# A change to a kernel

A Trainium2 kernel in raw Bass. Each change is traced through the code before it is run; then its result is given, and at the end why.

## The inputs

From the reference program:

~~~python
D_MODEL = 1024
BATCH = 1
SEQ = 512
DEPTH = 1
ATTN_HEADS = 8
HEAD_DIM = 64
ATTN_WIDTH = ATTN_HEADS * HEAD_DIM
CONV_WIDTH = D_MODEL - ATTN_WIDTH
CONV_KERNEL = 31
D_FF = 2816
FFN_KERNEL = 3
BLOCK_Q = 128
IN_WIDTH = 3 * ATTN_WIDTH + 2 * CONV_WIDTH
EPS = 1e-6
MIX_WIDTH = D_MODEL
HG_HEADS = 4
HG_DK = 128
HG_DV = 128
HG_KEY_WIDTH = HG_HEADS * HG_DK
HG_VAL_WIDTH = HG_HEADS * HG_DV
HG_CHUNK = 64
ATT_HEADS = 8
ATT_KV_HEADS = 2
ATT_GROUP = ATT_HEADS // ATT_KV_HEADS
ATT_HD = 64
ATT_Q_WIDTH = ATT_HEADS * ATT_HD
ATT_KV_WIDTH = ATT_KV_HEADS * ATT_HD
WINDOW = 128
ATT_BLOCK = 128
HG_COLS = 2 * HG_KEY_WIDTH + 2 * HG_VAL_WIDTH
ATT_COLS = ATT_Q_WIDTH + 2 * ATT_KV_WIDTH
IN_COLS = HG_COLS + ATT_COLS
CONV_W = 3
_drawn_inputs = setup_inputs
def setup_inputs(seed=0):
    out = dict(first_inputs(seed))
    for name, value in second_inputs(seed + 1).items():
        if name != "x":
            out[name + "_2"] = value
    return out
def setup_inputs(seed=0):
    import zlib
    import numpy as np
    out = dict(_drawn_inputs(seed))
    spreads = {}
    factors = {'norm1_g': 3.983,
     'q_norm_g': 8.0,
     'k_norm_g': 8.0,
     'conv_dw_b': 4.268,
     'conv_ln_g': 5.813,
     'conv_ln_b': 8.0,
     'norm2_g': 4.181,
     'ffn_dw_b': 8.0,
     'norm_mix_w_2': 3.323,
     'b_attn_2': 47.008,
     'hg_norm_w_2': 18.988,
     'sinks_2': 64.0,
     'norm_ffn_w_2': 12.406,
     'conv_b_2': 17.893,
     'final_norm_w_2': 22.957}
    for name, (base, spread) in spreads.items():
        noise = np.random.default_rng([zlib.crc32(name.encode()), seed]).standard_normal(out[name].shape)
        drawn = base * np.exp(spread * noise) if base else spread * noise
        out[name] = __import__('jax').numpy.asarray(drawn.astype(out[name].dtype))
    for name, factor in factors.items():
        out[name] = (out[name] * factor).astype(out[name].dtype)
    return out
~~~

## The kernel

This version passes the check below. Parts that the changes do not touch are left out, as marked.

~~~python
from contextlib import ExitStack
import concourse.bass as bass
from concourse import mybir
ALU = mybir.AluOpType
ACT = mybir.ActivationFunctionType
F32 = mybir.dt.float32
F32R = mybir.dt.float32r
I32 = mybir.dt.int32
AX = mybir.AxisListType
P = 128
SEQ = 512
TT = SEQ // P
DM = 1024
KD = DM // P
DFF = 2816
KF = DFF // P
NUP = KF // 2
EPS = 1e-6
# ... lines 19 to 22 left out
U_IN, U_OUT, U_UP, U_DOWN = 0, 20, 28, 72
U_IN2, U_OUT2, U_UP2, U_DOWN2, U_END = 94, 116, 124, 168, 190
C_N1, C_N2, C_NM, C_NF = 0, 8, 16, 24
# ... lines 26 to 32 stand in the diff
GC = 27
FILL = (1, 3, 5, 7, 12, 17, 22, 27)
# ... lines 35 to 45 left out
):
    with ExitStack() as ctx:
        def sb(name, shape, dt=F32, stack=ctx):
            return stack.enter_context(nc.sbuf_tensor(name, shape, dt))
        def sem(name):
            return ctx.enter_context(nc.semaphore(name))
        xT = sb("xT", [P, KD, SEQ])
        h_hi = sb("h_hi", [P, KD, SEQ], F32R)
        h_lo = sb("h_lo", [P, KD, SEQ], F32R)
        w_raw = sb("w_raw", [P, 2, 2 * DM])
        w_hi = sb("w_hi", [P, 4, DM], F32R)
        w_lo = sb("w_lo", [P, 4, DM], F32R)
        ident = sb("ident", [P, P])
        ones = sb("ones", [P, P])
        par = sb("par", [P, 4, P])
        small = sb("small", [P, 64])
        stat, rstd, ss0, mhalf = (small[:, 4 * n:4 * n + 4] for n in range(4))
# ... lines 63 to 67 left out
        with ExitStack() as early:
# ... lines 69 to 73 left out
            selT = sb("selT", [16, 8, P], stack=early)
# ... lines 75 to 79 left out
            ntri_f = sb("ntri_f", [P, P], stack=early)
            ntri = sb("ntri", [P, P], F32R, stack=early)
# ... lines 82 to 88 stand in the diff
            zl = sb("zl", [P, 3, ZW], stack=early)
            sp_hi = sb("sp_hi", [P, 2, ZW], F32R, stack=early)
# ... lines 91 to 121 left out
        ps = ctx.enter_context(nc.psum_tensor("ps", [P, 8, SEQ], F32))
        s_raw = [sem(f"s_raw{n}") for n in range(2)]
        s_hi = sem("s_hi")
        s_lo = sem("s_lo")
        s_used = sem("s_used")
# ... lines 127 to 133 stand in the diff
        s_xT = sem("s_xT")
        s_ss0 = sem("s_ss0")
# ... lines 136 to 139 left out
        s_var = sem("s_var")
        s_rstd = sem("s_rstd")
        s_diag = sem("s_diag")
        s_rb = sem("s_rb")
        s_rbs = sem("s_rbs")
        s_scaled = sem("s_scaled")
        s_ht = sem("s_ht")
        s_hhi = sem("s_hhi")
        s_hlo = sem("s_hlo")
# ... lines 149 to 230 left out
        def chunks(t):
            return t.rearrange("p (c n) -> p c n", n=P)
# ... lines 233 to 235 left out
        def unit_raw(u, down):
            pair = w_raw[:, (u // 2) % 2, :]
            if down:
                return pair.rearrange("p (c n) -> p c n", c=2)[:, u % 2, :]
            return pair.rearrange("p (k c n) -> p k c n", k=KD, c=2)[:, :, u % 2, :]
        def unit_view(t, u, down):
            w = t[:, u % 4, :]
            return w if down else w.rearrange("p (k n) -> p k n", k=KD)
# ... lines 244 to 247 left out
        def _(sp):
            def pair(p, src, at=None, first=False):
                slot = p % 2 if at is None else at
                if not first:
                    sp.wait_ge(s_lo, 2 * p - 2)
                sp.dma_start(w_raw[:, slot, :].rearrange("p (k n) -> p k n", n=src.shape[-1]),
                             src).then_inc(s_raw[slot], 16)
            def cols(w, c0):
# ... lines 256 to 270 stand in the diff
                row(0, r0, a.rearrange("l (c p) -> (l c) p", p=P))
            for r0, a in ((C_QG, q_norm_g), (C_KG, k_norm_g)):
                row(0, r0, a, 0)
                row(0, r0, a, 64)
# ... lines 275 to 282 stand in the diff
                with sp.Fori(0, NUP) as i:
                    pair(u0 // 2 + 2 * i, cols(gate, 256 * i), at=(u0 // 2) % 2)
                    pair(u0 // 2 + 1 + 2 * i, cols(val, v0 + 256 * i), at=(u0 // 2 + 1) % 2)
            def down(w, u0):
                pair(u0 // 2, rows(w, 0))
                with sp.Fori(0, 5) as i:
                    pair(u0 // 2 + 1 + 2 * i, rows(w, 4 * i + 2), at=(u0 // 2 + 1) % 2)
# ... lines 290 to 298 left out
            for n, (t, half, bank) in enumerate(OUT_TILES):
                sp.wait_ge(s_fin2 if n % 2 else s_fin, n // 2 + 1)
                sp.dma_start(out[0, t * P:(t + 1) * P, 512 * half:512 * (half + 1)],
                             obuf[:, n, :]).then_inc(s_st, 16)
            sp.wait_ge(s_st, 16 * 8)
        @block.gpsimd
        def _(pool):
            pool.memset(ident[:], 0.0).then_inc(s_const, 1)
            pool.memset(ones[:], 1.0).then_inc(s_const, 1)
            pool.memset(mhalf[:], -0.5).then_inc(s_const, 1)
            pool.wait_ge(s_const, 3)
# ... lines 310 to 332 stand in the diff
                pool.wait_ge(s_hi, at + 4 * i + 1)
                down = is_down(at)
                pool.tensor_tensor(unit_view(w_lo, at, down), unit_raw(at, down),
                                   unit_view(w_hi, at, down).bitcast(F32), ALU.subtract).then_inc(s_lo, 1)
            def rests(u0, n):
                if n >= 8:
                    with pool.Fori(0, n // 4) as i:
                        for c in range(4):
                            rest(u0 + c, i)
                    u0, n = u0 + 4 * (n // 4), n % 4
                for c in range(n):
                    rest(u0 + c)
# ... lines 345 to 353 stand in the diff
            def step(ins):
# ... lines 355 to 359 left out
            step(pool.tensor_tensor(total, cy[:, 0, :], cy[:, 1, :], ALU.add))
# ... lines 361 to 363 left out
            for c in range(CT):
                pool.tensor_tensor(cy[:, c, :], cy[:, c, :], row, ALU.subtract).then_inc(s_ln, 1)
# ... lines 366 to 368 left out
            for c in range(1, CT):
# ... lines 370 to 376 stand in the diff
            for c in range(CT):
                pool.wait_ge(s_mhi, 2 + c + 1)
                pool.tensor_tensor(h_lo[:, CT + c, :], cy[:, c, :], h_hi[:, CT + c, :].bitcast(F32),
                                   ALU.subtract).then_inc(s_clo, 1)
            def add_squares(n, m):
# ... lines 382 to 384 left out
                pool.tensor_tensor(htmp[:, 0, :], htmp[:, 0, :], sq[:, m % 2, :], ALU.add).then_inc(s_acc, 1)
            def projected(n, u0):
                for m in range(KD - 1):
                    rests(u0 + m, 1)
# ... lines 389 to 402 stand in the diff
            def link(ins):
# ... lines 404 to 407 left out
            for lv in range(7):
# ... lines 409 to 412 left out
                link(pool.affine_select(out=upper, in_=upper, compare_op=ALU.is_ge, fill=0, base=0,
                                        pattern=[[-2 * m, n], [0, m]], channel_multiplier=1))
                link(pool.affine_select(out=upper, in_=upper, compare_op=ALU.is_ge, fill=0, base=m - 1,
                                        pattern=[[2 * m, n], [0, m]], channel_multiplier=-1))
# ... lines 417 to 419 left out
            link(pool.affine_select(out=band[:, 0:P], in_=band[:, 0:P], compare_op=ALU.is_gt, fill=NEG, base=0,
                                    pattern=[[1, P]], channel_multiplier=-1))
            link(pool.affine_select(out=band[:, P:], in_=band[:, P:], compare_op=ALU.is_ge, fill=NEG, base=0,
                                    pattern=[[-1, P]], channel_multiplier=1))
            assert steps[1] == GC
            rests(U_IN2 + 6, 12)
            def times_queries(i):
                j, m = i // 8, 1 << (i % 8 - 1)
                pool.wait_ge(s_e, 7 * j + i % 8)
                up = halves(ee[:, i % 3, :], m)[:, :, 1, :]
# ... lines 430 to 451 stand in the diff
                act.add_instruction(mybir.InstLoadActFuncSet(name=nc.get_next_instruction_name(),
                                                             act_func_set_id=n, ins=[], outs=[]))
            def lead(at, i=0):
                act.wait_ge(s_raw[(at // 2) % 2], 16 * (at // 4 + 1) + 16 * i)
                if at >= 4:
                    act.wait_ge(s_used, at + 4 * i - 3)
# ... lines 458 to 479 stand in the diff
                    act.wait_ge(s_used, u + 1)
                    if c < 2:
                        act.activation(cy[:, 2 * i + c, :], ps[:, c, :], ACT.Sigmoid).then_inc(s_take, 1)
# ... lines 483 to 490 stand in the diff
                lead(u + 4)
                act.wait_ge(s_take, u + 1)
                act.activation(sqk[:, u - 8, :], qk[:, u - 8, :], ACT.Square).then_inc(s_qsq, 1)
            def value(t):
                if t < TT - 1:
# ... lines 496 to 498 left out
                act.activation(vtok[:, t, :], ps[:, t, :], ACT.Copy).then_inc(s_vc, 1)
# ... lines 500 to 505 left out
            act.activation(nvar[:, 1, :], nvar[:, 1, :], ACT.Exp, scale=-0.5).then_inc(s_qr, 1)
# ... lines 507 to 510 left out
            for s in range(AH + 3):
                if s >= 3 and (s - 3) % 2 == 1:
                    j = (s - 3) // 2
                    act.wait_ge(s_pv, 2 * j + 2)
                    act.activation(h_hi[:, j, :], ps[:, 6, :], ACT.Copy).then_inc(s_mhi, 1)
                if s == 2:
# ... lines 517 to 523 stand in the diff
                    act.wait_ge(s_z, s + 1)
# ... lines 525 to 528 left out
                    act.activation(z, z, ACT.Exp, scale=-1.0).then_inc(s_ab, 1)
# ... lines 530 to 534 left out
                if s == 7:
                    for c in range(CT):
                        act.wait_ge(s_ly, c + 1)
                        act.activation(cy[:, c, :], cy[:, c, :], ACT.Silu, scale=par[:, 0, C_LG + c:C_LG + c + 1],
                                       bias=par[:, 0, C_LB + c:C_LB + c + 1]).then_inc(s_ls, 1)
# ... lines 540 to 550 left out
            def projected(n, u0, gcol):
                for m in range(KD - 1):
                    lead(u0 + m)
                    squares(n, m)
                gain_hi(n, gcol)
                squares(n, KD - 1)
                lead(u0 + KD - 1)
            projected(1, U_OUT + 4, C_N2)
            def ffn(lay, u0, wcol, bcol):
                def quad(i, leads, wait=True):
                    j0 = KF * lay + 2 * i
                    def tap0(c):
                        act.activation(cv[:, c, :], ps[:, c, :], ACT.Identity,
                                       scale=par[:, 1 + lay, bass.ds(2 * KF + 2 * i + c, 1)],
# ... lines 565 to 637 left out
            def exponentials(n):
# ... lines 639 to 641 left out
                for a in range(4):
                    act.activation(p[:, a, lo:], p[:, a, lo:], ACT.Exp, bias=w[:, 1, a:a + 1],
                                   accum_out=w[:, 3, a:a + 1]).then_inc(s_pe, 1)
# ... lines 645 to 691 left out
            for i in range(32):
# ... lines 693 to 702 left out
                if i in FILL:
                    t = FILL.index(i)
                    if t < 3:
                        act.wait_ge(s_vh, t + 1)
                        act.activation(vh[:, t, :], ps[:, t, :], ACT.Copy).then_inc(s_take2, 1)
                    elif t == 3:
                        act.wait_ge(s_used, U_IN2 + 18)
                        act.activation(vh[:, t, :], ps[:, t, :], ACT.Copy).then_inc(s_take2, 1)
# ... lines 711 to 720 left out
            for j in range(4):
                act.wait_ge(s_g2, j + 1)
                act.activation(h_hi[:, j, :], kk[:, j, :], ACT.Copy).then_inc(s_g2hi, 1)
            projected(3, U_OUT2 + 4, C_NF)
# ... lines 725 to 731 stand in the diff
                act.activation(obuf[:, n, :], ps[:, bank, :], ACT.Copy, scale=rstd[:, t:t + 1]).then_inc(s_fin2, 1)
        @block.vector
        def _(dve):
            counts = {}
            def link(ins, s, base=0):
# ... lines 737 to 754 stand in the diff
                dve.tensor_tensor(diag[:], ident[:, None, :].to_broadcast([P, TT, P]),
                                  rstd[:, :, None].to_broadcast([P, TT, P]), ALU.mult).then_inc(s_diag, 1)
            def variance(src, div):
                dve.tensor_scalar(stat[:], src, 1.0 / div, EPS, ALU.mult, ALU.add).then_inc(s_var, 1)
            def normalize(n, rb_n, gcol, bank):
                def rest(k):
                    dve.wait_ge(s_hhi, KD * n + k + 1)
                    dve.tensor_tensor(h_lo[:, k, :], htmp[:, k % 2, :], h_hi[:, k, :].bitcast(F32),
                                      ALU.subtract).then_inc(s_hlo, 1)
                dve.wait_ge(s_rb, rb_n)
                for k in range(KD):
                    if k >= 2:
                        dve.wait_ge(s_hlo, KD * n + k - 1)
                    dve.scalar_tensor_tensor(htmp[:, k % 2, :], xT[:, k, :], par[:, 0, gcol + k:gcol + k + 1],
                                             ps[:, bank, :], ALU.mult, ALU.mult).then_inc(s_ht, 1)
                    if k >= 1:
                        rest(k - 1)
                rest(KD - 1)
            def gain_lo(n, gcol):
                for k in range(KD):
# ... lines 775 to 785 stand in the diff
                    j = 2 * i + c
# ... lines 787 to 790 left out
                for c in range(2):
                    j = 2 * i + c
                    dve.tensor_scalar(cy[:, j, :], glu[:, j, 0:SEQ], par[:, 3, j:j + 1],
                                      par[:, 0, C_CB + j:C_CB + j + 1], ALU.mult, ALU.add).then_inc(s_tap, 1)
# ... lines 795 to 816 left out
            for s in range(AH + 3):
                if s >= 3 and (s - 3) % 2 == 1:
                    j = (s - 3) // 2
                    dve.wait_ge(s_mhi, j + 1 + (CT if j >= 2 else 0))
                    dve.tensor_tensor(h_lo[:, j, :], ps[:, 6, :], h_hi[:, j, :].bitcast(F32),
                                      ALU.subtract).then_inc(s_mlo, 1)
# ... lines 823 to 825 left out
                if s < AH:
                    z = zl[:, s % 3, :]
                    dve.wait_ge(s_l, s + 1)
                    link(dve.scalar_tensor_tensor(z, zps(s), 0.0, z, ALU.max, ALU.add), s_sp)
                    if s >= 2:
                        dve.wait_ge(s_tail, s - 1)
                    link(dve.tensor_copy(sp_hi[:, s % 2, :], z), s_sp)
# ... lines 833 to 839 stand in the diff
            def norm(n, rb_n, gcol):
                dve.wait_ge(s_stat, STATS[n] + 3)
                variance(ps[:, 4, 0:TT], DM)
                if gcol is not None:
                    spread(rb_n)
                    normalize(n, rb_n, gcol, 5)
            def norm_later(n, rb_n, gcol, lay):
                gain_lo(n, gcol)
                dve.wait_ge(s_stat, STATS[n] + 3)
                variance(ps[:, 4, 0:TT], DM)
                spread(rb_n)
                if lay:
                    dve.wait_ge(s_scaled, 4 * NUP)
                dve.wait_ge(s_rb, rb_n)
                dve.tensor_copy(rbs[:], ps[:, 5, :]).then_inc(s_rbs, 1)
# ... lines 855 to 861 stand in the diff
                    def scaled(c):
                        dve.wait_ge(s_used, (U_UP2 if lay else U_UP) + 4 * i + c + 1)
                        dve.tensor_tensor(ps[:, c, :], ps[:, c, :], rbs[:], ALU.mult).then_inc(s_scaled, 1)
                    for c in range(2):
                        w = 1 + lay
                        scaled(c)
                        dve.wait_ge(s_t0, j0 + c + 1)
                        dve.scalar_tensor_tensor(cv[:, c, 1:], ps[:, c, 0:SEQ - 1],
                                                 par[:, w, bass.ds(KF + 2 * i + c, 1)], cv[:, c, 1:],
                                                 ALU.mult, ALU.add).then_inc(s_tp, 1)
                        dve.wait_ge(s_tp, j0 + c + 1)
                        dve.scalar_tensor_tensor(cv[:, c, 2:], ps[:, c, 0:SEQ - 2],
                                                 par[:, w, bass.ds(2 * i + c, 1)], cv[:, c, 2:],
                                                 ALU.mult, ALU.add).then_inc(s_conv, 1)
                    for c in range(2):
                        scaled(2 + c)
                        dve.wait_ge(s_silu, j0 + c + 1)
                        dve.wait_ge(s_scaled, 2 * j0 + 3 + c)
                        dve.tensor_tensor(cv[:, c, :], cv[:, c, :], ps[:, 2 + c, :], ALU.mult).then_inc(s_gv, 1)
                    for c in range(2):
                        dve.wait_ge(s_ahi, j0 + c + 1)
                        dve.tensor_tensor(a_lo[:, bass.ds(2 * i + c, 1), :].rearrange("p a n -> p (a n)"),
                                          cv[:, c, :],
                                          a_hi[:, bass.ds(2 * i + c, 1), :].rearrange("p a n -> p (a n)").bitcast(F32),
                                          ALU.subtract).then_inc(s_alo, 1)
                with dve.Fori(0, NUP) as i:
                    quad(i)
            def down(lay, end):
                for m in range(KD - 1):
                    residual(m, (m + 4) % 8, s_out, (KD - 1) * lay + m + 1)
# ... lines 892 to 900 stand in the diff
            def o_lo(n):
                b, g = n // 2, n % 2
                dve.wait_ge(s_ohi, n + 1)
                dve.tensor_tensor(m_lo[:, 2 * g:2 * g + 2, b * P:(b + 1) * P],
                                  ps[:, 6, 0:2 * P].rearrange("p (j q) -> p j q", j=2),
                                  m_hi[:, 2 * g:2 * g + 2, b * P:(b + 1) * P].bitcast(F32),
                                  ALU.subtract).then_inc(s_olo, 1)
# ... lines 908 to 1004 left out
            def after(i):
                j, lv = i // 8, i % 8
                if lv == 4:
# ... lines 1008 to 1016 stand in the diff
            for i in range(34):
# ... lines 1018 to 1036 left out
            def gated_lo(j):
                dve.wait_ge(s_g2hi, j + 1)
                dve.tensor_tensor(h_lo[:, j, :], kk[:, j, :], h_hi[:, j, :].bitcast(F32),
                                  ALU.subtract).then_inc(s_g2lo, 1)
# ... lines 1041 to 1046 left out
            after(31)
            gated(3)
# ... lines 1049 to 1059 stand in the diff
                dve.tensor_scalar(obuf[:, n, :], ps[:, bank, :], rstd[:, t:t + 1], None,
                                  ALU.mult).then_inc(s_fin, 1)
        @block.tensor
        def _(pe):
            def unit_mms(bank, at, k, first, last, hi=h_hi, lo=h_lo, used=False):
                whi, wlo = (unit_view(w, at, False)[:, k, :] for w in (w_hi, w_lo))
                pe.matmul(ps[:, bank, :], whi, hi[:, k, :], start=first, stop=False, skip_group_check=True)
                pe.matmul(ps[:, bank, :], whi, lo[:, k, :], start=False, stop=False, skip_group_check=True)
                mm = pe.matmul(ps[:, bank, :], wlo, hi[:, k, :], start=False, stop=last, skip_group_check=True)
                if used:
                    mm.then_inc(s_used, 1)
            def unit(at, bank, i=0, order=range(KD)):
                pe.wait_ge(s_lo, at + 4 * i + 1)
                for n, k in enumerate(order):
                    unit_mms(bank, at, k, n == 0, n == KD - 1, used=(n == KD - 1))
            def pair_first(at, n, banks, before=None):
                pe.wait_ge(s_lo, at + 2)
                for k in range(KD):
                    if before and k in before:
                        before[k]()
                    pe.wait_ge(s_hlo, KD * n + k + 1)
                    for c in range(2):
                        unit_mms(banks[c], at + c, k, k == 0, k == KD - 1, used=(k == KD - 1))
            def first_quad(at, n, free):
                for c in range(2):
                    free(c)
                pair_first(at, n, (0, 1))
                for c in (2, 3):
# ... lines 1088 to 1112 stand in the diff
                    unit(U_IN + c, c, i)
            def values(t, done, ks=range(KD)):
                for k in ks:
                    for n, (a, w) in enumerate(((h_hi, w_hi), (h_lo, w_hi), (h_hi, w_lo))):
                        rhs = w[:, :, k * P:(k + 1) * P]
                        mm = pe.matmul(ps[:, t, :].rearrange("p (s n) -> p s n", n=P), a[:, k, t * P:(t + 1) * P], rhs,
# ... lines 1119 to 1125 stand in the diff
            mm.then_inc(s_qst, 1)
            pe.wait_ge(s_lo, 20)
            for t in range(TT):
# ... lines 1129 to 1131 left out
            for j in range(8):
                if j >= 4:
                    pe.wait_ge(s_qn, j - 3)
                pe.matmul(ps[:, 4 + j % 4, :], selT[:, j, :], nvar[:, 1, :], start=True, stop=True).then_inc(s_qb, 1)
# ... lines 1136 to 1173 left out
            def convolution_part(m):
                pe.wait_ge(s_lo, U_OUT + m + 1)
# ... lines 1176 to 1178 left out
            for s in range(AH + 2):
                if s < AH:
                    scores(s)
                if s == 1:
                    pe.wait_ge(s_ln, 3)
# ... lines 1184 to 1190 stand in the diff
                    pe.wait_ge(s_ln, LN_STEPS)
                    sums(7, sq[:, 0, :], True, True)
# ... lines 1193 to 1222 left out
            def ffn(lay, u0, n, rb_n):
                pe.wait_ge(s_x, 16 * lay + 8)
                pair_first(u0, n, (0, 1), {3: lambda: stream_sums(n, 7)})
                pe.wait_ge(s_lo, u0 + 3)
                for k in range(KD):
                    if k == 4:
                        spread(rb_n, 5)
                    unit_mms(2, u0 + 2, k, k == 0, k == KD - 1, used=(k == KD - 1))
                unit(u0 + 3, 3)
                with pe.Fori(1, NUP) as i:
                    for c in range(4):
                        pe.wait_ge(s_conv if c < 2 else s_gv, KF * lay + 2 * i + c % 2 - 1)
                        unit(u0 + c, c, i)
            def down(lay, u0, n, m_done, between=lambda: None):
# ... lines 1237 to 1259 left out
                pe.wait_ge(s_lo, u0 + KF)
# ... lines 1261 to 1266 left out
                    if m < KD - 1:
                        mm.then_inc(s_out, 1)
# ... lines 1269 to 1277 stand in the diff
                if c >= 2:
                    pe.wait_ge(s_take2, c - 1)
                unit(U_IN2 + 2 + c, c)
                if c == 0:
                    pe.wait_ge(s_take2, 2)
                    for t in range(TT):
                        mm = pe.transpose(ps[:, 6, t * P:(t + 1) * P], vT[:, t * P:(t + 1) * P], ident[:])
                    mm.then_inc(s_vtp, 1)
            def sliding_scores(n):
# ... lines 1287 to 1289 left out
                for a in range(4):
                    half, tile = a % 2, 2 * g + a // 2
# ... lines 1292 to 1306 left out
            def sliding_outputs(n):
                b, g = n // 2, n % 2
                pe.wait_ge(s_pT, n + 1 if n < 2 else 2 * n)
                first = 1 if n < 2 else 0
# ... lines 1311 to 1357 left out
            def after(i):
# ... lines 1359 to 1372 left out
                    mm.then_inc(s_pvh, 1)
                if lv == 3:
# ... lines 1375 to 1381 stand in the diff
                    whi, wlo = (unit_view(w, U_OUT2 + m, False)[:, k, :] for w in (w_hi, w_lo))
                    for n, (w, a) in enumerate(((whi, t_hi), (whi, t_lo), (wlo, t_hi))):
                        mm = pe.matmul(ps[:, m % 4, :], w, a[:, at, :], start=(first and k == ks[0] and n == 0),
# ... lines 1385 to 1387 left out
            def attention_part(m):
                pe.wait_ge(s_take2, 19 + m)
                pe.wait_ge(s_lo, U_OUT2 + m + 1)
                unit2(m, (4, 5, 6, 7), True, False)
            def fill(i):
# ... lines 1393 to 1429 left out
            for m in range(KD):
                if m < 4:
                    unit2(m, (3,), False, True)
                else:
                    pe.wait_ge(s_x, 16 + m - 3)
                    pe.wait_ge(s_lo, U_OUT2 + m + 1)
                    unit2(m, (4, 5, 6, 7, 0), True, False)
                    if m == KD - 1:
# ... lines 1438 to 1448 stand in the diff
                    m = 4 * half + f
                    pe.wait_ge(s_gx, m + 1)
                    mm = pe.transpose(ps[:, bank, f * P:(f + 1) * P], xT[:, m, t * P:(t + 1) * P], ident[:])
# ... lines 1452 to 1476 left out
~~~

## The check

Each version is built for the chip and then run in the instruction-level simulator with its race detector on. The run must end, and the outputs must be finite and agree with the reference within bounds. A version can fail by a data race, a semaphore race, a deadlock, NaN or inf, wrong values, a read of memory that it has not written, or a refusal by the build. The simulator fills memory that was never written with NaN and refuses most reads of bytes that still belong to an earlier tile.

## Change 1, to the kernel above

~~~diff
--- before.py
+++ after.py
@@ -26,7 +26,7 @@
 C_CB, C_LG, C_LB, C_LL, C_HG = 32, 36, 40, 44, 52
 C_FB, C_FB2, C_QG, C_KG, C_BA, C_FN = 53, 75, 97, 98, 99, 105
 PROWS = (113, 66, 66, 124)
-NPROW = 20
+NPROW = 19
 OUT_BANK = (0, 1, 2, 7, 0, 1, 2, 3)
 AH = 8
 LN_STEPS = 14
@@ -82,7 +82,7 @@
             nones = sb("nones", [P, P], F32R, stack=early)
             with ExitStack() as start:
                 xtok = sb("xtok", [P, TT, DM], stack=start)
-                xjunk = sb("xjunk", [P, DM], stack=start)
+                xs = sb("xs", [P, TT, DM], stack=start)
                 prow = sb("prow", [P, 4, P], stack=start)
             with ExitStack() as projecting:
                 sqk = sb("sqk", [P, 8, SEQ], stack=projecting)
@@ -127,7 +127,14 @@
         s_const = sem("s_const")
         s_cdve = sem("s_cdve")
         s_prow = sem("s_prow")
-        s_xin = [sem(f"s_xin{n}") for n in range(2)]
+        s_xin = [sem(f"s_xin{t}") for t in range(TT)]
+        s_g1 = sem("s_g1")
+        s_g1p = sem("s_g1p")
+        s_xr = sem("s_xr")
+        s_xTa = sem("s_xTa")
+        s_v0 = sem("s_v0")
+        s_r0 = sem("s_r0")
+        s_xs = sem("s_xs")
         s_pp = sem("s_pp")
         s_par = sem("s_par")
         s_xp = sem("s_xp")
@@ -256,15 +263,16 @@
                 return w[0].rearrange("(k p) n -> p k n", p=P)[:, :, bass.ds(c0, 2 * P)]
             def rows(w, k0):
                 return w[0].rearrange("(k p) n -> p k n", p=P)[:, bass.ds(k0, 2), :]
-            for n in range(2):
-                sp.dma_start(xtok[:, 2 * n:2 * n + 2, :],
-                             x[0, 2 * n * P:2 * (n + 1) * P, :].rearrange("(t p) d -> p t d", p=P)).then_inc(s_xin[n], 16)
+            for t in range(TT):
+                sp.dma_start(xtok[:, t, :], x[0, t * P:(t + 1) * P, :]).then_inc(s_xin[t], 16)
+            sp.dma_start(prow[C_N1:C_N1 + KD, 0, :], norm1_g.rearrange("l (c p) -> (l c) p", p=P)).then_inc(s_g1, 16)
             A0, B0, V0 = 1536, 2048, 1024
             in_cols = [B0, A0, B0 + 256, A0 + 256, 0, 256, 512, 768, V0, V0 + 256]
-            pair(0, cols(w_in, in_cols[0]), first=True)
+            for n in range(2):
+                pair(n, cols(w_in, in_cols[n]), first=True)
             def row(t, r0, src, c0=0):
                 sp.dma_start(prow[r0:r0 + src.shape[0], t, c0:c0 + src.shape[1]], src).then_inc(s_prow, 16)
-            for r0, a in ((C_N1, norm1_g), (C_N2, norm2_g), (C_NM, norm_mix_w_2), (C_NF, norm_ffn_w_2),
+            for r0, a in ((C_N2, norm2_g), (C_NM, norm_mix_w_2), (C_NF, norm_ffn_w_2),
                           (C_CB, conv_dw_b), (C_LG, conv_ln_g), (C_LB, conv_ln_b), (C_LL, lb_logits_2),
                           (C_HG, hg_norm_w_2), (C_FB, ffn_dw_b), (C_FB2, conv_b_2), (C_BA, b_attn_2),
                           (C_FN, final_norm_w_2.rearrange("(l n) -> l n", l=1))):
@@ -275,8 +283,8 @@
             for t, a in ((1, ffn_dw_w), (2, conv_w_2), (3, conv_dw_w)):
                 row(t, 0, a.rearrange("l k (c p) -> (l k c) p", p=P))
             sp.dma_start(sinkb[:], sinks_2.to_broadcast([P, 8])).then_inc(s_sink, 16)
-            for n, c0 in enumerate(in_cols[1:]):
-                pair(n + 1, cols(w_in, c0), first=n == 0)
+            for n in range(2, len(in_cols)):
+                pair(n, cols(w_in, in_cols[n]))
             for n in range(4):
                 pair(U_OUT // 2 + n, cols(w_out, 256 * n))
             def up(gate, val, v0, u0):
@@ -310,23 +318,28 @@
             pool.affine_select(out=ident[:], in_=ident[:], compare_op=ALU.not_equal, fill=1.0, base=0,
                                pattern=[[-1, P]], channel_multiplier=1).then_inc(s_const, 1)
             pool.memset(sel[:], 1.0).then_inc(s_const, 1)
-            pool.memset(selT[:], 1.0).then_inc(s_const, 1)
             pool.memset(lnone[:], 1.0 / (CT * P)).then_inc(s_const, 1)
             pool.memset(nmask[:], 0.0).then_inc(s_const, 1)
             pool.memset(ntri_f[:], -1.0).then_inc(s_const, 1)
             pool.memset(glu[:, :, 0:PAD], 0.0).then_inc(s_const, 1)
-            pool.wait_ge(s_const, 10)
+            pool.wait_ge(s_const, 9)
             pool.affine_select(out=sel[:], in_=sel[:], compare_op=ALU.is_ge, fill=0.0, base=0,
                                pattern=[[P, 8], [-64, 16]], channel_multiplier=1).then_inc(s_const, 1)
-            pool.affine_select(out=selT[:], in_=selT[:], compare_op=ALU.is_ge, fill=0.0, base=0,
-                               pattern=[[P, 8], [1, P]], channel_multiplier=-64).then_inc(s_const, 1)
             pool.affine_select(out=nmask[:], in_=nmask[:], compare_op=ALU.is_gt, fill=NEG, base=0,
                                pattern=[[1, P]], channel_multiplier=-1).then_inc(s_const, 1)
             pool.affine_select(out=ntri_f[:], in_=ntri_f[:], compare_op=ALU.is_ge, fill=0.0, base=0,
                                pattern=[[-1, P]], channel_multiplier=1).then_inc(s_const, 1)
-            pool.wait_ge(s_const, 14)
+            pool.wait_ge(s_const, 12)
             pool.affine_select(out=sel[:], in_=sel[:], compare_op=ALU.is_ge, fill=0.0, base=63,
                                pattern=[[-P, 8], [64, 16]], channel_multiplier=-1).then_inc(s_const, 1)
+            for t in range(TT):
+                pool.wait_ge(s_v0, t + 1)
+                pool.tensor_tensor(rstd[:, t:t + 1], stat[:, t:t + 1], mhalf[:, t:t + 1], ALU.pow).then_inc(s_r0, 1)
+            pool.memset(selT[:], 1.0).then_inc(s_const, 1)
+            pool.wait_ge(s_const, 14)
+            pool.affine_select(out=selT[:], in_=selT[:], compare_op=ALU.is_ge, fill=0.0, base=0,
+                               pattern=[[P, 8], [1, P]], channel_multiplier=-64).then_inc(s_const, 1)
+            pool.wait_ge(s_const, 15)
             pool.affine_select(out=selT[:], in_=selT[:], compare_op=ALU.is_ge, fill=0.0, base=63,
                                pattern=[[-P, 8], [-1, P]], channel_multiplier=64).then_inc(s_const, 1)
             def rest(at, i=0):
@@ -345,9 +358,8 @@
             def inverse_root(n):
                 pool.wait_ge(s_var, n)
                 pool.tensor_tensor(rstd[:], stat[:], mhalf[:], ALU.pow).then_inc(s_rstd, 1)
-            rests(U_IN, 1)
-            inverse_root(1)
-            rests(U_IN + 1, 3)
+            pool.wait_ge(s_lo, 2)
+            rests(U_IN + 2, 2)
             rests(U_IN + 4, 16)
             rests(U_OUT, 4)
             n_ln = [0]
@@ -370,7 +382,7 @@
                 step(pool.tensor_tensor(htmp[:, c % 2, :], cy[:, c, :], cy[:, c, :], ALU.mult))
                 step(pool.tensor_tensor(total, total, htmp[:, c % 2, :], ALU.add))
             assert n_ln[0] == LN_STEPS
-            inverse_root(2)
+            inverse_root(1)
             pool.wait_ge(s_lc, 2)
             for c in range(CT):
                 pool.tensor_tensor(cy[:, c, :], cy[:, c, :], row, ALU.mult).then_inc(s_ly, 1)
@@ -389,14 +401,14 @@
                     if 1 <= m <= 5:
                         add_squares(n, m)
             projected(1, U_OUT + 4)
-            inverse_root(3)
+            inverse_root(2)
             rests(U_UP + 3, 1)
             rests(U_UP + 4, 40)
             rests(U_DOWN, 22)
             rests(U_IN2, 2)
             for m in range(1, 6):
                 add_squares(2, m)
-            inverse_root(4)
+            inverse_root(3)
             rests(U_IN2 + 2, 4)
             pool.wait_ge(s_used, U_IN2)
             steps = [s_gc, 0]
@@ -430,22 +442,22 @@
                 pool.tensor_tensor(up, up, halves(qq[:, j, :], m)[:, :, 1, :], ALU.mult).then_inc(s_eq, 1)
             for i in range(32):
                 if i > 8 and i % 8 == 5:
-                    inverse_root(4 + i // 8)
+                    inverse_root(3 + i // 8)
                 if i % 8:
                     times_queries(i)
                 if i == 8:
                     rests(U_IN2 + 18, 4)
                 if i - 1 in FILL[4:]:
                     rests(U_OUT2 + FILL[4:].index(i - 1), 1)
+            inverse_root(7)
+            projected(3, U_OUT2 + 4)
             inverse_root(8)
-            projected(3, U_OUT2 + 4)
-            inverse_root(9)
             rests(U_UP2 + 3, 1)
             rests(U_UP2 + 4, 40)
             rests(U_DOWN2, 22)
             for m in range(1, 6):
                 add_squares(4, m)
-            inverse_root(10)
+            inverse_root(9)
         @block.scalar
         def _(act):
             def table(n):
@@ -458,22 +470,31 @@
                 down = is_down(at)
                 act.activation(unit_view(w_hi, at, down), unit_raw(at, down), ACT.Copy).then_inc(s_hi, 1)
             for t in range(TT):
-                act.wait_ge(s_xin[t // 2], 16)
-                if t:
-                    act.wait_ge(s_ss0, t)
-                act.activation(xjunk[:], xtok[:, t, :], ACT.Square, accum_out=ss0[:, t:t + 1]).then_inc(s_ss0, 1)
-            for u in range(4):
-                lead(u)
+                act.wait_ge(s_xin[t], 16)
+                act.activation(xs[:, t, :], xtok[:, t, :], ACT.Square, accum_out=ss0[:, t:t + 1]).then_inc(s_ss0, 1)
+            for half in range(2):
+                act.wait_ge(s_xr, 2 * TT - 1 + half)
+                act.activation(xT[:, 4 * half:4 * half + 4, (TT - 1) * P:], chunks(ps[:, 2 + half, :]),
+                               ACT.Copy).then_inc(s_xTa, 1)
+            lead(0)
+            act.wait_ge(s_par, 1)
+            for k in range(KD):
+                if k == 1:
+                    lead(1)
+                act.wait_ge(s_xp, k + 1)
+                act.activation(h_hi[:, k, :], ps[:, 4 + k % 4, :], ACT.Copy,
+                               scale=par[:, 0, C_N1 + k:C_N1 + k + 1]).then_inc(s_hhi, 1)
+            lead(2)
+            lead(3)
             def norm_hi(n):
                 for k in range(KD):
-                    act.wait_ge(s_ht, KD * (n // 2) + k + 1)
+                    act.wait_ge(s_ht, k + 1)
                     act.activation(h_hi[:, k, :], htmp[:, k % 2, :], ACT.Copy).then_inc(s_hhi, 1)
             def gain_hi(n, gcol):
                 act.wait_ge(s_x, 8 * n)
                 for k in range(KD):
                     act.activation(h_hi[:, k, :], xT[:, k, :], ACT.Copy,
                                    scale=par[:, 0, gcol + k:gcol + k + 1]).then_inc(s_hhi, 1)
-            norm_hi(0)
             for i in range(2):
                 for c in range(4):
                     u = 4 * i + c
@@ -483,8 +504,7 @@
                     else:
                         act.activation(glu[:, 2 * i + c - 2, PAD:PAD + SEQ], ps[:, c, :], ACT.Copy).then_inc(s_take, 1)
                     lead(u + 4)
-            act.wait_ge(s_par, 4)
-            act.wait_ge(s_ss0, TT)
+            act.wait_ge(s_par, 5)
             for u in range(8, 16):
                 act.wait_ge(s_used, u + 1)
                 act.activation(qk[:, u - 8, :], ps[:, u % 4, :], ACT.Copy).then_inc(s_take, 1)
@@ -517,7 +537,7 @@
                     act.wait_ge(s_mean, 1)
                     act.activation(sq[:, 1, :], ps[:, 7, :], ACT.Copy).then_inc(s_lc, 1)
                 if s == 6:
-                    act.wait_ge(s_rb, 2)
+                    act.wait_ge(s_rb, 1)
                     act.activation(sq[:, 1, :], ps[:, 7, :], ACT.Copy).then_inc(s_lc, 1)
                 if s < AH:
                     z = zl[:, s % 3, :]
@@ -725,7 +745,7 @@
             ffn(1, U_UP2, 2, C_FB2)
             down(4, U_DOWN2, False)
             final_gain(KD - 1)
-            act.wait_ge(s_rstd, 10)
+            act.wait_ge(s_rstd, 9)
             for n in range(1, 8, 2):
                 t, half, bank = OUT_TILES[n]
                 act.wait_ge(s_ft, n + 1)
@@ -737,18 +757,52 @@
                 counts[s] = counts.get(s, base) + 1
                 ins.then_inc(s, 1)
                 dve.wait_ge(s, counts[s])
-            dve.wait_ge(s_const, 14)
+            def raw(n):
+                t, half = n // 2, n % 2
+                dve.wait_ge(s_xr, n + 1)
+                dve.tensor_copy(xT[:, 4 * half:4 * half + 4, t * P:(t + 1) * P], chunks(ps[:, n % 4, :])).then_inc(s_xT, 1)
+            def token_variance(t):
+                dve.wait_ge(s_ss0, t + 1)
+                dve.tensor_scalar(stat[:, t:t + 1], ss0[:, t:t + 1], 1.0 / DM, EPS, ALU.mult, ALU.add).then_inc(s_v0, 1)
+            def token_scale(t):
+                dve.wait_ge(s_r0, t + 1)
+                dve.tensor_scalar(xs[:, t, :], xtok[:, t, :], rstd[:, t:t + 1], None, ALU.mult).then_inc(s_xs, 1)
+            raw(0)
+            raw(1)
+            token_variance(0)
+            raw(2)
+            raw(3)
+            token_variance(1)
+            dve.wait_ge(s_g1p, 1)
+            dve.tensor_copy(par[:, 0, 0:KD], ps[:, 7, 0:KD]).then_inc(s_par, 1)
+            token_scale(0)
+            token_variance(2)
+            raw(4)
+            token_scale(1)
+            token_variance(3)
+            raw(5)
+            token_scale(2)
+            token_scale(3)
+            def rest(at):
+                dve.wait_ge(s_hi, at + 1)
+                dve.tensor_tensor(unit_view(w_lo, at, False), unit_raw(at, False),
+                                  unit_view(w_hi, at, False).bitcast(F32), ALU.subtract).then_inc(s_lo, 1)
+            for k in range(KD):
+                if k < 2:
+                    rest(k)
+                dve.wait_ge(s_hhi, k + 1)
+                dve.scalar_tensor_tensor(h_lo[:, k, :], ps[:, 4 + k % 4, :], par[:, 0, C_N1 + k:C_N1 + k + 1],
+                                         h_hi[:, k, :].bitcast(F32), ALU.mult, ALU.subtract).then_inc(s_hlo, 1)
+            dve.wait_ge(s_const, 13)
             dve.tensor_copy(ntri[:], ntri_f[:]).then_inc(s_cdve, 1)
             dve.tensor_scalar(nones[:], ones[:], -1.0, None, ALU.mult).then_inc(s_cdve, 1)
             dve.tensor_copy(identr[:], ident[:]).then_inc(s_cdve, 1)
             dve.tensor_copy(nmask2[:], nmask[:, None, :].to_broadcast([P, 2, P])).then_inc(s_cdve, 1)
-            for m in range(KD):
-                dve.wait_ge(s_xp, m + 1)
-                dve.tensor_copy(xT[:, m, :], ps[:, 4 + m % 4, :]).then_inc(s_xT, 1)
             for t, n in enumerate(PROWS):
+                c = KD if t == 0 else 0
                 dve.wait_ge(s_pp, t + 1)
-                dve.tensor_copy(par[:, t, 0:n], ps[:, t, 0:n]).then_inc(s_par, 1)
-            dve.wait_ge(s_par, 4)
+                dve.tensor_copy(par[:, t, c:n], ps[:, 3, t * P + c:t * P + n]).then_inc(s_par, 1)
+            dve.wait_ge(s_par, 5)
             dve.tensor_scalar(gq8[:], par[:, 0, C_QG:C_QG + 1], 0.125, None, ALU.mult).then_inc(s_cdve, 1)
             def spread(n):
                 dve.wait_ge(s_rstd, n)
@@ -775,11 +829,6 @@
                     dve.wait_ge(s_hhi, KD * n + k + 1)
                     dve.scalar_tensor_tensor(h_lo[:, k, :], xT[:, k, :], par[:, 0, gcol + k:gcol + k + 1],
                                              h_hi[:, k, :].bitcast(F32), ALU.mult, ALU.subtract).then_inc(s_hlo, 1)
-            dve.wait_ge(s_ss0, TT)
-            variance(ss0[:], DM)
-            spread(1)
-            dve.wait_ge(s_xT, KD)
-            normalize(0, 1, C_N1, 5)
             for i in range(2):
                 dve.wait_ge(s_take, 8 * i // 2 + 4)
                 for c in range(2):
@@ -833,7 +882,7 @@
                     dve.tensor_tensor(sp_lo[:, s % 2, :], z, sp_hi[:, s % 2, :].bitcast(F32),
                                       ALU.subtract).then_inc(s_spl, 1)
                 if s == 4:
-                    spread(2)
+                    spread(1)
             def residual(m, bank, sem, value):
                 dve.wait_ge(sem, value)
                 dve.tensor_tensor(xT[:, m, :], xT[:, m, :], ps[:, bank, :], ALU.add).then_inc(s_x, 1)
@@ -855,7 +904,7 @@
                 dve.wait_ge(s_rbs, lay + 1)
             for m in range(KD):
                 residual(m, OUT_BANK[m], s_used, U_OUT + m + 1)
-            norm_later(1, 3, C_N2, 0)
+            norm_later(1, 2, C_N2, 0)
             def ffn(lay):
                 def quad(i):
                     j0 = KF * lay + 2 * i
@@ -892,9 +941,9 @@
                 residual(KD - 1, 3, s_used, end)
             ffn(0)
             down(0, U_IN2)
-            norm(2, 4, C_NM)
+            norm(2, 3, C_NM)
             l0, l1 = (par[:, 0, C_LL + 4 * r:C_LL + 4 * r + 4] for r in range(2))
-            dve.wait_ge(s_par, 1)
+            dve.wait_ge(s_par, 2)
             link(dve.tensor_tensor(lbt[:, 0, :], l0, l1, ALU.max), s_lb)
             link(dve.tensor_tensor(lbt[:, 1, :], l0, lbt[:, 0, :], ALU.subtract), s_lb)
             link(dve.tensor_tensor(lbt[:, 2, :], l1, lbt[:, 0, :], ALU.subtract), s_lb)
@@ -1008,9 +1057,9 @@
                     dve.wait_ge(s_stat, STATS[2] + 3 + j + 1)
                     variance(ps[:, 7, 0:TT], P)
                 if lv == 5:
-                    spread(5 + j)
+                    spread(4 + j)
                 if lv == 7:
-                    dve.wait_ge(s_rb, 5 + j)
+                    dve.wait_ge(s_rb, 4 + j)
                     dve.scalar_tensor_tensor(kk[:, j, :], htmp[:, j % 2, :], par[:, 0, C_HG:C_HG + 1],
                                              ps[:, 7, :], ALU.mult, ALU.mult).then_inc(s_yn, 1)
             dve.wait_ge(s_po, 8)
@@ -1049,11 +1098,11 @@
             gated_lo(3)
             for m in range(KD):
                 residual(m, m % 4, s_used, U_OUT2 + m + 1)
-            norm_later(3, 9, C_NF, 1)
+            norm_later(3, 8, C_NF, 1)
             ffn(1)
             down(1, U_END)
-            norm(4, 10, None)
-            dve.wait_ge(s_rstd, 10)
+            norm(4, 9, None)
+            dve.wait_ge(s_rstd, 9)
             for n in range(0, 8, 2):
                 t, half, bank = OUT_TILES[n]
                 dve.wait_ge(s_ft, n + 1)
@@ -1088,25 +1137,51 @@
                     free(c)
                     unit(at + c, c)
             pe.wait_ge(s_const, 4)
-            for m in range(KD):
+            for n in range(2 * TT):
+                t, half = n // 2, n % 2
+                if half == 0:
+                    pe.wait_ge(s_xin[t], 16)
+                if n >= 4:
+                    pe.wait_ge(s_xT, n - 3)
+                for f in range(4):
+                    m = 4 * half + f
+                    mm = pe.transpose(ps[:, n % 4, f * P:(f + 1) * P], xtok[:, t, m * P:(m + 1) * P], ident[:])
+                mm.then_inc(s_xr, 1)
+                if n == 3:
+                    pe.wait_ge(s_g1, 16)
+                    pe.transpose(ps[:, 7, 0:KD], prow[C_N1:C_N1 + KD, 0, :], ident[0:KD, 0:KD]).then_inc(s_g1p, 1)
+            def scaled_transposes(m):
+                if m == 3:
+                    pe.wait_ge(s_par, 1)
                 if m >= 4:
-                    pe.wait_ge(s_xT, m - 3)
+                    pe.wait_ge(s_hlo, m - 3)
                 for t in range(TT):
-                    if m == 0 and t % 2 == 0:
-                        pe.wait_ge(s_xin[t // 2], 16)
-                    mm = pe.transpose(ps[:, 4 + m % 4, t * P:(t + 1) * P], xtok[:, t, m * P:(m + 1) * P], ident[:])
+                    if m == 0:
+                        pe.wait_ge(s_xs, t + 1)
+                    mm = pe.transpose(ps[:, 4 + m % 4, t * P:(t + 1) * P], xs[:, t, m * P:(m + 1) * P], ident[:])
                 mm.then_inc(s_xp, 1)
-            pe.wait_ge(s_prow, 16 * NPROW)
-            for t, n in enumerate(PROWS):
-                pe.transpose(ps[:, t, 0:n], prow[0:n, t, :], ident[0:n, 0:n]).then_inc(s_pp, 1)
+            for m in range(4):
+                scaled_transposes(m)
             def spread(n, bank):
                 pe.wait_ge(s_diag, n)
                 pe.matmul(ps[:, bank, :], ones[:], diag[:].rearrange("p t n -> p (t n)"),
                           start=True, stop=True, skip_group_check=True).then_inc(s_rb, 1)
-            pe.wait_ge(s_xT, KD)
-            spread(1, 5)
-            pe.wait_ge(s_par, 4)
-            first_quad(U_IN, 0, lambda c: None)
+            pe.wait_ge(s_lo, 1)
+            for k in range(KD):
+                pe.wait_ge(s_hlo, k + 1)
+                for c in range(2):
+                    if k == 0 and c == 1:
+                        pe.wait_ge(s_lo, 2)
+                    unit_mms(c, U_IN + c, k, k == 0, k == KD - 1, used=(k == KD - 1))
+                if k < 4:
+                    scaled_transposes(k + 4)
+            pe.wait_ge(s_xTa, 2)
+            pe.wait_ge(s_prow, 16 * NPROW)
+            for t, n in enumerate(PROWS):
+                pe.transpose(ps[:, 3, t * P:t * P + n], prow[0:n, t, :], ident[0:n, 0:n]).then_inc(s_pp, 1)
+            unit(U_IN + 2, 2)
+            pe.wait_ge(s_par, 5)
+            unit(U_IN + 3, 3)
             with pe.Fori(1, 4) as i:
                 for c in range(4):
                     pe.wait_ge(s_take, 4 * i + c - 3)
@@ -1119,7 +1194,7 @@
                                        start=(k == 0 and n == 0), stop=(k == KD - 1 and n == 2), skip_group_check=True)
                 if ks[-1] == KD - 1:
                     mm.then_inc(done, 1) if t < TT - 1 else mm.then_inc(s_used, 4)
-            pe.wait_ge(s_ht, KD)
+            pe.wait_ge(s_hlo, KD)
             for j in range(8):
                 pe.wait_ge(s_qsq, j + 1)
                 mm = pe.matmul(ps[0:16, 4, :], sel[:, j, :], sqk[:, j, :], start=(j == 0), stop=(j == 7))
@@ -1184,7 +1259,7 @@
                     pe.matmul(ps[:, 7, :], lnone[:], sq[:, 0, :], start=True, stop=True,
                               skip_group_check=True).then_inc(s_mean, 1)
                 if s == 5:
-                    spread(2, 7)
+                    spread(1, 7)
                 if 1 <= s <= AH:
                     tails(s - 1)
                 if s == 3:
@@ -1269,9 +1344,9 @@
                 between()
                 for m in (5, 6, 7):
                     stream_sums(m_done, m)
-            ffn(0, U_UP, 1, 3)
+            ffn(0, U_UP, 1, 2)
             down(0, U_DOWN, 1, 2)
-            spread(4, 5)
+            spread(3, 5)
             pe.wait_ge(s_x, 16)
             pair_first(U_IN2, 2, (2, 3))
             for c in range(4):
@@ -1375,7 +1450,7 @@
                     pe.wait_ge(s_oc, 2 * j + 2)
                     sums(7, sq[:, j % 2, :], True, True)
                 if lv == 6:
-                    spread(5 + j, 7)
+                    spread(4 + j, 7)
             def unit2(m, ks, first, last):
                 for k in ks:
                     t_hi, t_lo, at = (h_hi, h_lo, k) if k < 4 else (m_hi, m_lo, k - 4)
@@ -1438,11 +1513,11 @@
                         stream_sums(3, 5)
                     unit2(m, (1, 2, 3), False, True)
             stream_sums(3, 6)
-            ffn(1, U_UP2, 3, 9)
+            ffn(1, U_UP2, 3, 8)
             def result(n):
                 t, half, bank = OUT_TILES[n]
                 if bank == 4:
-                    pe.wait_ge(s_var, 10)
+                    pe.wait_ge(s_var, 9)
                 else:
                     pe.wait_ge(s_x, 24 + (bank - 4) % 8 + 1)
                 for f in range(4):
~~~

### Trace

Step 1. Hunks in order.
- NPROW 20→19; xjunk (4 KiB) becomes xs (16 KiB) in stack `start`.
- s_xin has four semaphores; seven new semaphores are added.
- SP: four x loads, norm1_g under s_g1, pairs 0 and 1 first, then 19 rows.
- Pool: selT is built later, four [P,1] pows, units 0 and 1 leave its rests, inverse_root numbers drop by one.
- ACT: squares into xs, two copies into xT, h_hi from banks 4..7 scaled by par.
- DVE: raw, token_variance, token_scale, rest(0), rest(1), h_lo from PSUM, par copies from bank 3.
- PE: raw transposes in banks 0..3, gain in bank 7, scaled transposes in 4..7, four prow transposes all in bank 3.
- Later hunks renumber s_rstd, s_diag, s_rb, s_var and s_par.

Step 2. Space and aliasing. `start` holds 16+16+2 = 34 KiB, against 22 before. It closes before sqk (16 KiB) and before zl and sp_hi. ZW and the later buffers are left out, so no total can be formed. sqk shares bytes with xtok. ACT writes it after s_used 9, PE has finished its transposes by then, and DVE's token_scale precedes the s_hlo that PE awaited. No early overlap appears.

Step 3. s_const. Three memsets give 3, ident 4, then sel, lnone, nmask, ntri_f and glu give 9: `wait_ge(s_const, 9)` fits. Three selects give 12, sel's second 13, selT's memset 14, its selects 15 and 16. DVE's wait for 13 covers ntri_f and nmask. The total stays 16.

Step 4. DMA counts. The row list loses one entry: 12 + 4 + 3 = 19, which matches NPROW. prow rows 0..7 come under s_g1, which PE awaits at n == 3, so `prow[0:113, 0, :]` is fully written. Each s_xin serves one DMA and is awaited at 16. Pair 2 waits for s_lo 2, reached by DVE's rest(0) and rest(1); the pool waits for 2 before it increments for unit 2, so the two incrementers cannot be confused.

Step 5. Raw transposes. n=0 writes bank 0; n=4 writes it again after s_xT 1, that is after raw(0). n=7 writes bank 3 after s_xT 4, after raw(3). DVE takes n=0..5. ACT takes n=6 (s_xr 7, bank 2) and n=7 (s_xr 8, bank 3) into columns 384.. of xT. All eight half-tiles are covered. Does DVE see ACT's part? s_xTa 2 → PE → s_pp → DVE orders it before any residual.

Step 6. Token scaling. ACT's junk into xs[t] ends with s_ss0 t+1; DVE waits for it, then s_v0, the pool's pow, s_r0, then token_scale overwrites xs[t]. That closes the write-after-write. mhalf was awaited through s_const. The DVE order raw0, raw1, var0, raw2, raw3, var1, par, scale0, var2, raw4 and so on needs s_xr 5 and 6 only after s_xT 4, and s_g1p comes at n=3. No cycle appears.

Step 7. Scaled transposes. m=0 waits for s_xs 1..4, and m=3 uses bank 7 after `wait_ge(s_par, 1)`, after the gain was read. m=4 reuses bank 4 after s_hlo 1, which follows s_hhi 1, so both readers are done. m=7 waits for s_hlo 4. Within a bank, ACT reads first and DVE after s_hhi k+1. DVE's reads of par are ordered through s_par 1 → ACT → s_hhi 1.

Step 8. Deadlock at units 0 and 1. PE waits for s_lo 1 (rest(0) after lead(0)), then s_hlo 1, then s_lo 2. ACT issues lead(1) at k==1 before waiting for s_xp 2; DVE's rest(1) comes after h_lo 0. That closes. k=4 needs scaled_transposes(4), issued after PE's k=0. Banks 0 and 1 were last read by raw(4) and raw(5), which precede s_xs 4 on DVE's FIFO. Unit 2 waits for s_lo 3 from the pool, fed by lead(2) after the ACT loop.

Step 9. The prow transposes. PE waits for s_xTa 2 and s_prow 304, then issues without a wait between them `pe.transpose(ps[:, 3, t * P:t * P + n], ...).then_inc(s_pp, 1)` for t = 0..3. Columns are 0..112, 128..193, 256..321 and 384..507, inside one 2 KiB bank. DVE runs `wait_ge(s_pp, t + 1)` and copies `ps[:, 3, t * P + c:t * P + n]`. At t=0 it needs s_pp 1 only. Is PE's transpose t=1 into bank 3 ordered against DVE's read of bank 3 at columns 8..112? PE has no wait on s_par until `pe.wait_ge(s_par, 5)` before unit 3, and DVE has no wait for s_pp 4 at t=0. Nothing orders them. The bytes are disjoint but the bank and all four quadrants are shared. The Trainium skill's page on PSUM says a TensorE write and a VectorE read in one bank and quadrant collide even at different columns, and asks for guarding by bank. The removed lines used bank t for each transpose, so reader and writer sat in different banks.

Step 10. Can timing hide it? DVE has four SBUF copies after its last h_lo, while PE still has k=7's six matmuls and may wait for s_prow. DVE can therefore already be waiting at s_pp 1 when the first transpose finishes, and its copy starts as t=1 runs. Overlap is likely, and in any case unordered.

Step 11. Renumbering. The pool's inverse_root runs 1, 2, 3, then 4, 5, 6 at i=13, 21, 29, then 7, 8, 9. The spreads are 1, 2, 3, 4+j, 8; norm 4 takes s_rstd 9, and result takes s_var 9. s_par reaches 1+4 = 5. The awaited s_ht k+1 in norm_hi matches a single normalize, now n=2. All agree in the printed lines.

Step 12. Weighing. Values, counts and progress hold on the printed lines. The one open place is bank 3, written by PE for t=1..3 while DVE reads t=0..2. It is met early, before any output. The remaining uncertainty is whether the detector treats disjoint columns of one bank as a conflict; by the bank rule it should. The forecast is a PSUM bank conflict, reported as a data race.

Verdict before the run: it fails with a data race (chance of passing: 38 in 100).

### Result

The version failed with a data race.

~~~text
PsumBankConflict: PSUM bank conflict (core 0): DVE READ(ps) and the earlier PE WRITE(ps) both use PSUM bank 3, partitions 0-31, and nothing orders them: the earlier instruction is PE instruction #117 and engine DVE is only synchronized with PE instructions through #114.
Prior Instruction I-3567 :  PE Matmult out=[dt.float32@ps_set+1920:[[4096, 128], [1, 124]]] in=[dt.float32@ident_set:[[128, 124], [1, 124]], dt.float32@prow_set+384:[[512, 124], [1, 128]]] start_tensor_calc=True stop_tensor_calc=True is_transpose=True tile_size=(128, 128) tile_position=(0, 0)  update:S[s_pp]++1
Current Instruction I-2083 : DVE TensorCopy wait:S[s_pp]>=1 out=[dt.float32@par_set+8:[[512, 128], [1, 105]]] in=[dt.float32@ps_set+1544:[[4096, 128], [1, 105]]]  update:S[s_par]++1
~~~

## Trying a fix

Step 9 found this. PE #117 is the t=3 transpose (1920 = 3·512 + 384, 124 columns); the DVE copy at 1544, 105 columns, is t=0, synchronized only through #114. Every bank 3 read must wait for all four s_pp increments.

~~~diff
--- before.py
+++ after.py
@@ -801,5 +801,5 @@
             for t, n in enumerate(PROWS):
                 c = KD if t == 0 else 0
-                dve.wait_ge(s_pp, t + 1)
+                dve.wait_ge(s_pp, len(PROWS))
                 dve.tensor_copy(par[:, t, c:n], ps[:, 3, t * P + c:t * P + n]).then_inc(s_par, 1)
             dve.wait_ge(s_par, 5)
~~~

All four PE writes of bank 3 now precede the first DVE copy, and PE's next write there, unit 3, already waits for s_par 5. The four transposes need nothing from these copies, so no cycle arises and no count changes. The risk is a second fault in the renumbering or in reused buffers, partly in left-out lines, that this early stop hid; the printed counts agree, so a pass is likelier. Chance of passing: 82 in 100.

The patched version passed the check.

The run confirms the added order (the patched version was not run on a chip). The patch cures the fault: all four transposes finish before the first copy. It gives up the overlap of the first copies with the later transposes. "Every bank 3 read" is too wide: the earlier reads there, `raw(3)` on DVE under `s_xr` 4 and ACT's under `s_xr` 8, rightly need no `s_pp`; only the four DVE copies from bank 3 into `par` do.

## Why change 1 failed

The deciding rule is on the Trainium skill's PSUM page: two engines in one bank and quadrant at once collide even at disjoint columns, so the guard goes by bank. Before the change each transpose had its own bank, `ps[:, t, 0:n]`, so a wait for one piece was enough. On a chip an overlap raises `PSUM_COLLISION` and can spoil the read, so values copied into `par` could be wrong on a chip (not run).

The trace in hindsight. The forecast was right. Step 9 decided it: it set the four unguarded transposes in bank 3 beside a copy that waits for too few of them, and named the earlier kernel's separate banks as the lost protection. The recount holds: 12 + 4 + 3 = 19 rows, 304 for `s_prow`, 16 for `s_const`, 5 for `s_par`. The result settles step 12's doubt: the checker does count disjoint columns of one bank. Step 10's "Overlap is likely" is a timing guess that the verdict does not need, since missing order is what is reported. Step 2 rested on left-out buffer lines; the patched version's pass shows no space or overlap fault there.

To carry over. When PSUM outputs that had a bank each are packed into one bank, recheck every per-piece wait: a wait for the reader's own columns is not enough. Each write by one engine and each read by another in the same bank and quadrant must be ordered one way or the other: the reader waits for the later writes too, as here, or those writes wait for the read.
